# A change to a kernel

A Trainium2 kernel in Tile for eight cores. Each change is traced through the code before it is run; then its result is given, and at the end why.

## The inputs

From the reference program:

~~~python
D_MODEL = 1024
BATCH = 1
SEQ = 128
DEPTH = 1
DEC_BATCH = 1
DEC_SEQ = 512
PAST_LEN = 128
GRID_W = 64
D_HYENA = 1024
N_HEADS = 16
HEAD_DIM = 64
D_ATTN = N_HEADS * HEAD_DIM
WIN_ROWS_MAX = 8
WIN_COLS = 16
FILTER_EMB = 33
FILTER_BANDS = (FILTER_EMB - 1) // 2
FILTER_HIDDEN = 64
DECAY_TARGET = 1e-2
FAST_DECAY_PCT = 0.3
SLOW_DECAY_PCT = 1.5
MIN_DECAY = math.log(DECAY_TARGET) / SLOW_DECAY_PCT
MAX_DECAY = math.log(DECAY_TARGET) / FAST_DECAY_PCT
DECAY_SHIFT = 0.05
LN_EPS = 1e-5
ALPHA = (2.0 * DEPTH) ** 0.25
BETA = (8.0 * DEPTH) ** -0.25
D_IN = 4 * D_HYENA + 4 * D_ATTN + 2 * D_MODEL
NEG_INF = -1e30
kernel_name = "hyena_natten_gated_deepnorm_step"
~~~

The reference program's inputs, by name, type and shape, before any split over the cores:

~~~text
x_prompt: bfloat16 [1, 128, 1024]
x_sample: bfloat16 [1, 512, 1024]
c: bfloat16 [1, 1024]
cache_k: bfloat16 [1, 1, 128, 16, 64]
cache_v: bfloat16 [1, 1, 128, 16, 64]
c_ctx: bfloat16 [1024]
w_ada: bfloat16 [1, 1024, 3072]
b_ada: bfloat16 [1, 3072]
w_in: bfloat16 [1, 1024, 10240]
conv_w: bfloat16 [1, 3, 3072]
conv_b: bfloat16 [1, 3072]
filt_w1: bfloat16 [1, 33, 64]
filt_b1: bfloat16 [1, 64]
filt_w2: bfloat16 [1, 64, 64]
filt_b2: bfloat16 [1, 64]
filt_w3: bfloat16 [1, 64, 2048]
filt_freq: bfloat16 [1, 2, 64]
hyena_d: bfloat16 [1, 1024]
rpb: bfloat16 [1, 16, 15, 31]
w_bh: bfloat16 [1, 1024, 1024]
w_ba: bfloat16 [1, 1024, 1024]
w_out: bfloat16 [1, 1024, 1024]
ln_g: bfloat16 [1, 1024]
ln_b: bfloat16 [1, 1024]
~~~

## The kernel

This version passes the check below.

~~~python
import math
import ml_dtypes
import numpy as np
import concourse.bass as bass
from concourse import mybir
BF = mybir.dt.bfloat16
F32 = mybir.dt.float32
ACT = mybir.ActivationFunctionType
ALU = mybir.AluOpType
AX = mybir.AxisListType
MESH = ("core_a", "core_b", "hbm")
GROUPS = [list(range(8))]
NEG = -1e30
ALPHA = 2.0 ** 0.25
LN_EPS = 1e-5
BANDS = 16
def input_shard_spec():
    return {
        "cache_k": (None, None, None, MESH, None),
        "cache_v": (None, None, None, MESH, None),
        "rpb": (None, MESH, None, None),
        "hyena_d": (None, MESH),
        "c": (None, MESH),
        "c_ctx": (MESH,),
        "w_ada": (None, MESH, None),
    }
def bf(a):
    return np.ascontiguousarray(np.asarray(a, np.float64).astype(np.float32).astype(ml_dtypes.bfloat16))
def zfeat(L):
    t = np.linspace(0.0, 1.0, L).astype(np.float32).astype(np.float64)[:, None]
    bands = np.linspace(1e-4, BANDS - 1, BANDS).astype(np.float32).astype(np.float64)[None]
    w = 2.0 * math.pi * np.arange(L, dtype=np.float64)[:, None] / L
    return np.concatenate([t, np.cos(bands * w), -np.sin(bands * w)], axis=-1)
def make_consts():
    zs, zp = zfeat(512), zfeat(128)
    z = np.concatenate([zs[0::2], zs[1::2], zp], 0).T
    hi = bf(z).astype(np.float64)
    zc = bf(np.concatenate([hi, z - hi], 0).reshape(66, 8, 80).transpose(1, 0, 2).reshape(528, 80))
    deltas = np.abs(np.linspace(math.log(1e-2) / 1.5, math.log(1e-2) / 0.3, 1024))
    ts, tp = np.linspace(0, 1, 512), np.linspace(0, 1, 128)
    dec = np.concatenate(
        [
            (np.exp(-np.concatenate([ts[0::2], ts[1::2]])[:, None] * deltas) + 0.05) * 2.0 ** -9,
            (np.exp(-tp[:, None] * deltas) + 0.05) * 2.0 ** -7,
        ],
        0,
    )
    dec = bf(dec.reshape(5, 128, 8, 128).transpose(2, 1, 0, 3).reshape(8 * 128, 640))
    f = np.arange(256)
    t = np.arange(256)
    th = math.pi / 1024
    te = np.outer(2 * t, 2 * f + 1) * th
    to = np.outer(2 * t + 1, 2 * f + 1) * th
    tile2 = lambda m: m.reshape(2, 128, 256).transpose(1, 0, 2).reshape(128, 512)
    fw = [tile2(m) for m in (np.cos(te), np.sin(te), np.cos(to), np.sin(to))]
    iv = [tile2(m) for m in (np.cos(te).T, np.sin(te).T)]
    a = np.outer(np.arange(128), 2 * np.arange(128) + 1) * (math.pi / 256)
    xp = [np.cos(a), np.sin(a), np.cos(a).T, np.sin(a).T]
    dft = bf(np.concatenate(fw + iv + xp, 1))
    q2 = np.arange(128) % 16
    qc = (15 - q2)[:, None]
    kc24, kc32 = np.arange(24)[None], np.arange(32)[None]
    inw = lambda kc, c0: np.where((kc >= c0) & (kc < c0 + 16), 0.0, NEG)
    m0 = inw(kc24, np.clip(qc - 8, 0, 48))
    m1 = inw(kc32, qc)
    m3 = inw(kc24 + 40, np.clip(48 + qc - 8, 0, 48))
    misc = bf(np.concatenate([np.eye(128), np.eye(128)[::-1], m0, m1, m3], 1))
    return zc, dec, dft, misc
def kernel(tc, ins, outs):
    nc = tc.nc
    zc_np, dec_np, dft_np, misc_np = make_consts()
    zc_d = nc.inline_tensor(zc_np, name="zc_const")
    dec_d = nc.inline_tensor(dec_np, name="dec_const")
    dft_d = nc.inline_tensor(dft_np, name="dft_const")
    misc_d = nc.inline_tensor(misc_np, name="misc_const")
    pad_d = nc.inline_tensor(np.zeros((1, 128), ml_dtypes.bfloat16), name="pad_const")
    w_in = ins["w_in"][0].rearrange("(k p) c -> p k c", p=128)
    x_p, x_s = ins["x_prompt"][0], ins["x_sample"][0]
    PE, AC, DV = mybir.EngineType.PE, mybir.EngineType.Activation, mybir.EngineType.DVE
    sync, vec, act, pool = nc.sync, nc.vector, nc.scalar, nc.gpsimd
    from contextlib import ExitStack
    with ExitStack() as es:
        sb = es.enter_context(tc.sbuf_pool(name="sb", bufs=1))
        wk = es.enter_context(tc.sbuf_pool(name="wk", bufs=3))
        dr = es.enter_context(tc.tile_pool(name="dr", bufs=1, space=bass.MemoryType.DRAM))
        pp = es.enter_context(tc.psum_pool(name="pp", bufs=1))
        NB = dict(mm=2, S=2, T=1, O=1, d=2)
        def bank(tag, dt=F32):
            return pp.tile([128, 512 if dt == F32 else 1024], dt, tag=tag, bufs=NB[tag], name="ps_" + tag)
        def mm(out, lhsT, rhs, start, stop):
            nc.tensor.matmul(out, lhsT, rhs, start=start, stop=stop)
        def tt(eng, out, a, b, op):
            eng.tensor_tensor(out=out, in0=a, in1=b, op=op)
        def ts(eng, out, a, s1, s2, op0, op1):
            eng.tensor_scalar(out=out, in0=a, scalar1=s1, scalar2=s2, op0=op0, op1=op1)
        def stt(out, a, s, b, op0, op1):
            vec.scalar_tensor_tensor(out=out, in0=a, scalar=s, in1=b, op0=op0, op1=op1)
        def ftile(name):
            return wk.tile([128, 640], F32, tag="f", bufs=5, name=name)
        cond = sb.tile([128, 2], BF, name="cond")
        wada = sb.tile([128, 16, 128], BF, name="wada")
        wadg = sb.tile([128, 8, 128], BF, name="wadg")
        misc = sb.tile([128, 336], BF, name="misc")
        ident, antid = misc[:, 0:128], misc[:, 128:256]
        masks = misc[:, 256:336]
        rowb = sb.tile([24, 128], BF, name="rowb")
        rowf = sb.tile([8, 128], BF, name="rowf")
        rowc = sb.tile([16, 128], BF, name="rowc")
        zc = sb.tile([66, 80], BF, name="zc")
        w1d = sb.tile([66, 128], BF, name="w1d")
        w2d = sb.tile([128, 64], BF, name="w2d")
        xin = sb.tile([128, 5, 1024], BF, name="xin")
        warmz = sb.tile([128, 512], BF, name="warmz")
        modl = sb.tile([128, 32], F32, name="modl")
        modlg = sb.tile([128, 16], F32, name="modlg")
        vec.memset(warmz[:], 0.0)
        vec.memset(rowf[:], 0.0)
        vec.memset(rowc[:], 0.0)
        wa = ins["w_ada"][0].rearrange("p (j c) -> p j c", c=128)
        xsr = x_s.rearrange("(n p) d -> p n d", p=128)
        warm = sb.tile([80, 1], F32, name="warm")
        act.activation(warm[:], warmz[0:80, 0:1], ACT.Silu)
        act.dma_start(out=cond[:, 0:1], in_=ins["c"][0].rearrange("(p o) -> p o", o=1))
        sync.dma_start(out=wada[:], in_=wa[:, 0:16])
        sync.dma_start(out=cond[:, 1:2], in_=ins["c_ctx"][:].rearrange("(p o) -> p o", o=1))
        act.dma_start(out=misc[:], in_=misc_d[:, :])
        act.dma_start(out=rowb[:], in_=ins["b_ada"][0].rearrange("(j c) -> j c", c=128))
        ppid = pool.partition_id()
        pool.dma_start(out=zc[:], in_=zc_d[bass.ds(ppid * 66, 66), :])
        w1s, w2s = ins["filt_w1"][0], ins["filt_w2"][0]
        pool.dma_start(out=w1d[:, 0:64], in_=bass.AP(w1s.tensor, w1s.offset, [[0, 2], [64, 33], [1, 64]]))
        pool.dma_start(out=rowf[0:1, 0:64], in_=ins["filt_b1"][:, :])
        pool.dma_start(out=rowf[1:2, 0:64], in_=ins["filt_b2"][:, :])
        pool.dma_start(out=rowf[2:4, 0:64], in_=ins["filt_freq"][0])
        pool.dma_start(out=w2d[:], in_=bass.AP(w2s.tensor, w2s.offset, [[0, 2], [64, 64], [1, 64]]))
        for n in range(4):
            sync.dma_start(out=xin[:, n], in_=xsr[:, n])
        sync.dma_start(out=xin[:, 4], in_=x_p)
        pid = sync.partition_id()
        pcol = pid * 128
        win = sb.tile([128, 10, 8, 128], BF, name="win", tag="win")
        SEC = dict(v=0, x1=1, x0=2, gh=3, q=4, k=5, vv=6, ga=7, mh=8, ma=9)
        def load_w(*names):
            for n in names:
                s = SEC[n]
                sync.dma_start(out=win[:, s], in_=w_in[:, :, bass.ds(pcol + s * 1024, 128)])
        csil = sb.tile([128, 2], BF, name="csil")
        def mod_partial(out, w, n):
            ps = bank("d")
            for j in range(n):
                mm(ps[:, 2 * j : 2 * j + 2], w[:, j, :], csil[:], True, True)
            vec.tensor_copy(out=out[:], in_=ps[:, 0 : 2 * n])
        def gather(dst, src, kind="repeat"):
            pat = "R p f -> S p R f" if kind == "repeat" else "R P S F -> S P R F"
            with tc.collective(replica_groups=GROUPS, shared_outs=[dst], sems=1) as cc:
                (recv,) = cc.sems
                inc = cc.remote_dma_broadcast_einops(dst, src, remote_sem=recv, **{kind: pat})
                cc.wait_inc(recv, inc, acquire=[dst])
        es.enter_context(tc.manual_schedule(engines={PE, AC, DV}))
        for i in range(7):
            mm(bank("mm")[:, :], warmz[:, 0:128], warmz[:], True, True)
        act.activation(csil[:], cond[:], ACT.Silu)
        mod_partial(modl, wada, 16)
        modp = sb.tile([128, 8, 32], F32, name="modp")
        modpg = sb.tile([128, 8, 16], F32, name="modpg")
        gather(modp[:], modl[:])
        mark = dr.tile([1, 2], F32, name="mark")
        sync.dma_start(out=mark[:], in_=modl[0:1, 0:2])
        load_w("v", "x1")
        sync.dma_start(
            out=rowc[0:9, :], in_=ins["conv_w"][0].rearrange("k (s c) -> (k s) c", s=3)[:, bass.ds(pcol, 128)]
        )
        sync.dma_start(
            out=rowc[9:12, :], in_=ins["conv_b"][0].rearrange("(s c) -> s c", s=3)[:, bass.ds(pcol, 128)]
        )
        sync.dma_start(out=rowc[12:13, :], in_=ins["hyena_d"][:, :])
        rp = dr.tile([1, 1184], BF, name="rp")
        sync.dma_start(out=rp[:, 0:64], in_=pad_d[:, 0:64])
        sync.dma_start(out=rp[:, 64 : 64 + 930], in_=ins["rpb"][:, :, :, :].rearrange("o h a b -> o (h a b)"))
        sync.dma_start(out=rp[:, 994:1122], in_=pad_d[:, :])
        load_w("q", "k")
        sync.dma_start(out=wadg[:], in_=wa[:, 16:24])
        load_w("vv", "ga")
        brow = sb.tile([128, 2, 256], BF, name="brow")
        rpa = rp[:]
        for r in range(8):
            src = bass.AP(rpa.tensor, rpa.offset + 64 - 8 + r * 31, [[1, 16], [465, 2], [1, 256]])
            sync.dma_start(out=brow[16 * r : 16 * r + 16, :, :], in_=src)
        ck = sb.tile([128, 128], BF, name="ck")
        cv = sb.tile([128, 128], BF, name="cv")
        sync.dma_start(out=ck[:], in_=ins["cache_k"][0, 0].rearrange("t h d -> t (h d)"))
        sync.dma_start(out=cv[:], in_=ins["cache_v"][0, 0].rearrange("t h d -> t (h d)"))
        load_w("x0")
        w3 = sb.tile([64, 2, 128], BF, name="w3")
        sync.dma_start(
            out=w3[:], in_=ins["filt_w3"][0].rearrange("h (s c) -> h s c", s=2)[:, :, bass.ds(pcol, 128)]
        )
        dec = sb.tile([128, 5, 128], BF, name="dec")
        sync.dma_start(out=dec[:], in_=dec_d[bass.ds(pcol, 128), :].rearrange("p (n c) -> p n c", n=5))
        dft = sb.tile([128, 3584], BF, name="dft")
        sync.dma_start(out=dft[:], in_=dft_d[:, :])
        load_w("gh", "mh", "ma")
        wbh = sb.tile([128, 8, 1024], BF, name="wbh")
        wba = sb.tile([128, 8, 1024], BF, name="wba")
        wout = sb.tile([128, 8, 1024], BF, name="wout")
        xres = sb.tile([80, 1024], BF, name="xres")
        lng = sb.tile([80, 2, 1024], BF, name="lng")
        def load_b(t, n):
            src = ins[n][0].rearrange("(k p) c -> p k c", p=128)
            for i in range(4):
                sync.dma_start(out=t[:, 2 * i : 2 * i + 2], in_=src[:, 2 * i : 2 * i + 2])
        load_b(wbh, "w_bh")
        load_b(wba, "w_ba")
        sync.dma_start(out=xres[0:64, :], in_=x_s[bass.ds(pid * 64, 64), :])
        sync.dma_start(out=xres[64:80, :], in_=x_p[bass.ds(pid * 16, 16), :])
        load_b(wout, "w_out")
        for i, n in enumerate(("ln_g", "ln_b")):
            row = ins[n][:, :]
            sync.dma_start(out=lng[:, i], in_=bass.AP(row.tensor, row.offset, [[0, 80], [1, 1024]]))
        hT = sb.tile([128, 8, 640], BF, name="hT")
        def x_tile(n, eng):
            ps = bank(("mm", "mm", "S", "S", "O")[n], BF)
            for k in range(8):
                nc.tensor.transpose(ps[:, k * 128 : k * 128 + 128], xin[:, n, k * 128 : k * 128 + 128], ident)
            o, i = hT[:, :, n * 128 : n * 128 + 128], ps[:].rearrange("p (k t) -> p k t", k=8)
            if eng is act:
                act.copy(out=o, in_=i)
            else:
                vec.tensor_copy(out=o, in_=i)
        colb = sb.tile([128, 24], F32, name="colb")
        ps = bank("T", BF)
        nc.tensor.transpose(ps[:, 0:24], rowb[:], ident[0:24, 0:24])
        vec.tensor_copy(out=colb[:], in_=ps[:, 0:24])
        ts(vec, colb[:, 8:16], colb[:, 8:16], 1.0, 0.0, ALU.add, ALU.add)
        MAGIC = 1.5 * 2.0 ** 23
        colf = sb.tile([128, 8], F32, name="colf")
        fsc = sb.tile([128, 2], F32, name="fsc")
        s1 = sb.tile([128, 80], F32, name="s1")
        hl = sb.tile([128, 80], BF, name="hl")
        hfl = sb.tile([64, 80], BF, name="hfl")
        hf = sb.tile([64, 8, 80], BF, name="hf")
        def sin_layer(P, lhsT, rhs, layer, out):
            uu = wk.tile([128, 80], F32, tag="mlp", bufs=2, name="mlp_u")
            kk = wk.tile([128, 80], F32, tag="mlp", bufs=2, name="mlp_k")
            ps = bank("d")
            mm(ps[0:P, 0:80], lhsT, rhs, True, True)
            col = lambda t: t[0:P, layer : layer + 1]
            ts(vec, uu[0:P], ps[0:P, 0:80], col(colf), col(fsc), ALU.add, ALU.mult)
            ts(vec, kk[0:P], uu[0:P], MAGIC, MAGIC, ALU.add, ALU.subtract)
            tt(vec, uu[0:P], uu[0:P], kk[0:P], ALU.subtract)
            act.activation(out, uu[0:P], ACT.Sin, scale=6.283185)
        for n, eng in enumerate((act, vec, act, vec, act)):
            x_tile(n, eng)
        mod = sb.tile([128, 24, 2], F32, name="mod")
        def mod_sum(part, j0, n):
            vec.tensor_reduce(
                out=mod[:, j0 : j0 + n].rearrange("p j t -> p (j t)"), in_=part[:].rearrange("p r f -> p f r"),
                axis=AX.X, op=ALU.add,
            )
            tt(vec, mod[:, j0 : j0 + n], mod[:, j0 : j0 + n], colb[:, j0 : j0 + n, None].broadcast_to([128, n, 2]), ALU.add)
        mod_sum(modp, 0, 16)
        for k in range(8):
            sl = slice(0, 512)
            ts(vec, hT[:, k, sl], hT[:, k, sl], mod[:, 8 + k, 0:1], mod[:, k, 0:1], ALU.mult, ALU.add)
            sl = slice(512, 640)
            act.activation(hT[:, k, sl], hT[:, k, sl], ACT.Identity, scale=mod[:, 8 + k, 1:2], bias=mod[:, k, 1:2])
        def project(name, parts, tags=("mm", "d")):
            s = SEC[name]
            a = bank(tags[0])
            for k in range(8):
                mm(a[:, :], win[:, s, k, :], hT[:, k, 0:512], k == 0, k == 7)
                if parts and k % 2 == 1 and k < 7:
                    yield None
            b = bank(tags[1])
            for k in range(8):
                mm(b[:, 0:128], win[:, s, k, :], hT[:, k, 512:640], k == 0, k == 7)
            yield a, b
        def now(name, *tags):
            for r in project(name, 0, tags or ("mm", "d")):
                pass
            return r
        colc = sb.tile([128, 16], F32, name="colc")
        cwc = lambda tap, s: colc[:, 3 * tap + s : 3 * tap + s + 1]
        cbc = lambda s: colc[:, 9 + s : 10 + s]
        dcol = colc[:, 12:13]
        def conv(name, s, ab):
            a, b = ab
            t1 = ftile("cv1")
            o = sb.tile([128, 640], BF, name="cv_" + name)
            pieces = ((a, 0, 512), (b, 512, 128))
            for ps, o0, n in pieces:
                act.activation(t1[:, o0 : o0 + n], ps[:, 0:n], ACT.Identity, bias=cbc(s), scale=cwc(1, s))
            for ps, o0, n in pieces:
                stt(t1[:, o0 + 1 : o0 + n], ps[:, 0 : n - 1], cwc(0, s), t1[:, o0 + 1 : o0 + n], ALU.mult, ALU.add)
                stt(o[:, o0 : o0 + n - 1], ps[:, 1:n], cwc(2, s), t1[:, o0 : o0 + n - 1], ALU.mult, ALU.add)
            pool.tensor_copy(
                out=o[:].rearrange("p (n c) -> p n c", c=128)[:, 3:5, 127:128],
                in_=t1[:].rearrange("p (n c) -> p n c", c=128)[:, 3:5, 127:128],
            )
            return o
        qT = sb.tile([128, 640], BF, name="qT")
        kT = sb.tile([128, 640], BF, name="kT")
        vT = sb.tile([128, 512], BF, name="vT")
        vt = sb.tile([128, 5, 128], BF, name="vt")
        kv = sb.tile([128, 2, 128], BF, name="kv")
        kvall = sb.tile([128, 8, 256], BF, name="kvall", tag="kvall")
        bias = sb.tile([128, 2, 640], BF, name="bias")
        ckT = sb.tile([128, 128], BF, name="ckT")
        gate_a = sb.tile([128, 640], BF, name="gate_a")
        gate_h = sb.tile([128, 640], BF, name="gate_h")
        send_a = sb.tile([128, 8, 80], BF, name="send_a")
        send_h = sb.tile([128, 8, 80], BF, name="send_h")
        send_m = sb.tile([128, 2, 8, 80], BF, name="send_m")
        recv_a = sb.tile([128, 8, 80], BF, name="recv_a")
        recv_h = sb.tile([128, 8, 80], BF, name="recv_h")
        recv_m = sb.tile([128, 2, 8, 80], BF, name="recv_m")
        gsel = sb.tile([128, 8, 80], BF, name="gsel")
        G = sb.tile([80, 1024], F32, name="G")
        eps = sb.tile([80, 1], F32, name="eps")
        def key_order(out, ps):
            v = ps[:].rearrange("p (r c) -> p r c", c=64)
            vec.tensor_copy(
                out=out[:, 64:448].rearrange("p (b r c) -> p b r c", b=3, r=8),
                in_=v[:, :, 8:56].rearrange("p r (b c) -> p b r c", b=3),
            )
            for o, c0 in ((0, 0), (448, 56)):
                act.copy(out=out[:, o : o + 64].rearrange("p (r c) -> p r c", r=8), in_=v[:, :, c0 : c0 + 8])
        def silu_gate(out, ab):
            a, b = ab
            th = ftile("th")
            for ps, o0, n in ((a, 0, 512), (b, 512, 128)):
                act.activation(th[:, o0 : o0 + n], ps[:, 0:n], ACT.Tanh, scale=0.5)
            for ps, o0, n in ((a, 0, 512), (b, 512, 128)):
                stt(out[:, o0 : o0 + n], th[:, o0 : o0 + n], 1.0, ps[:, 0:n], ALU.add, ALU.mult)
        ab_v = now("v", "mm", "d")
        ps = bank("T", BF)
        nc.tensor.transpose(ps[:, 0:16], rowc[:], ident[0:16, 0:16])
        vec.tensor_copy(out=colc[:], in_=ps[:, 0:16])
        vh = conv("v", 0, ab_v)
        vec.tensor_copy(out=rowf[:, 64:128], in_=rowf[:, 0:64])
        vec.tensor_copy(out=w1d[:, 64:128], in_=w1d[:, 0:64])
        ps = bank("T", BF)
        nc.tensor.transpose(ps[:, 0:8], rowf[:], ident[0:8, 0:8])
        vec.tensor_copy(out=colf[:], in_=ps[:, 0:8])
        ts(vec, fsc[:], colf[:, 2:4], 1.0 / (2 * math.pi), 0.0, ALU.mult, ALU.add)
        ab_x1 = now("x1", "mm", "O")
        sin_layer(128, w1d[:], zc[:], 0, s1[:])
        x1 = conv("x1", 1, ab_x1)
        vec.tensor_copy(out=hl[:], in_=s1[:])
        tt(vec, hl[64:128], s1[64:128], hl[64:128], ALU.subtract)
        u = sb.tile([128, 640], BF, name="u")
        a, b = now("q", "S", "d")
        sin_layer(64, w2d[:], hl[:], 1, hfl[:])
        act.activation(warm[:], warmz[0:80, 0:1], ACT.Tanh)
        gather(hf[:], hfl[:])
        hfv = hf[:].rearrange("p r c -> p (r c)")
        act.activation(
            qT[:, 0:512].rearrange("p (g r c) -> p g r c", g=4, r=8),
            a[:].rearrange("p (r g c) -> p g r c", r=8, g=4), ACT.Copy, scale=0.125,
        )
        act.activation(qT[:, 512:640], b[:, 0:128], ACT.Copy, scale=0.125)
        mod_partial(modlg, wadg, 8)
        gather(modpg[:], modlg[:])
        pool.memset(eps[:], LN_EPS)
        a, b = now("k", "S", "O")
        key_order(kT, a)
        act.copy(out=kT[:, 512:640], in_=b[:, 0:128])
        for h in range(2):
            for bo, w, ro, mo in (
                (0, 8, 8, 0), (64, 16, 16, 8), (192, 16, 0, 24), (320, 16, 16, 40), (448, 16, 0, 56), (576, 8, 16, 72),
            ):
                lo = max(ro - 8, 0)
                tt(
                    pool, bias[:, h, bo : bo + 8 * w].rearrange("p (r c) -> p r c", r=8),
                    brow[:, h, lo : lo + 248].rearrange("p (r c) -> p r c", c=31)[:, :, ro - lo : ro - lo + w],
                    masks[:, None, mo : mo + w].broadcast_to([128, 8, w]), ALU.add,
                )
        ps = bank("mm")
        for k in range(8):
            mm(ps[:, :], win[:, 6, k, :], hT[:, k, 0:512], k == 0, k == 7)
        key_order(vT, ps)
        ps = bank("d")
        for k in range(8):
            mm(ps[:, 0:256], hT[:, k, 512:640], win[:, 5:7, k, :], k == 0, k == 7)
        act.copy(out=kv[:].rearrange("p a c -> p (a c)"), in_=ps[:, 0:256])
        tt(vec, u[:], vh[:], x1[:], ALU.mult)
        ps = bank("O", BF)
        nc.tensor.transpose(ps[:, 0:128], ck[:], ident)
        act.copy(out=ckT[:], in_=ps[:, 0:128])
        ab_ga = now("ga", "mm", "d")
        ps = bank("O", BF)
        for i, (o, w) in enumerate(((64, 128), (192, 128), (320, 128), (0, 64), (448, 64))):
            nc.tensor.transpose(ps[0:w, i * 128 : i * 128 + 128], vT[:, o : o + w], ident)
        act.copy(out=vt[:, 0:3].rearrange("p a c -> p (a c)"), in_=ps[:, 0:384])
        act.copy(out=vt[0:64, 3:5].rearrange("p a c -> p (a c)"), in_=ps[0:64, 384:640])
        gather(kvall[:], kv[:].rearrange("p a c -> p (a c)"))
        for i in range(2):
            sync.dma_start(
                out=outs[2 + i][0, 0].rearrange("t h d -> t (h d)").rearrange("t (r c) -> t r c", r=8),
                in_=kvall[:, :, i * 128 : i * 128 + 128],
            )
        silu_gate(gate_a, ab_ga)
        FW = dft[:, 0:2048].rearrange("p (m k f) -> p m k f", m=4, k=2)
        IV = dft[:, 2048:3072].rearrange("p (m k t) -> p m k t", m=2, k=2)
        XP = dft[:, 3072:3584].rearrange("p (m f) -> p m f", m=4)
        H = sb.tile([128, 2, 2, 2, 128], BF, name="H")
        Hp = sb.tile([128, 2, 128], BF, name="Hp")
        U = sb.tile([128, 2, 2, 2, 128], BF, name="U")
        Up = sb.tile([128, 2, 128], BF, name="Up")
        pq = sb.tile([128, 5, 2, 128], BF, name="pq")
        uT = sb.tile([128, 5, 128], BF, name="uT")
        wpq = sb.tile([64, 3, 128], BF, name="wpq")
        hfz = sb.tile([64, 2, 128], BF, name="hfz")
        flat = lambda t, i: t[:, i].rearrange("p a b c -> p (a b c)")
        def half_transform(par, rhs):
            ps = bank("d")
            for cs in range(2):
                for ft in range(2):
                    o = ps[:, (cs * 2 + ft) * 128 : (cs * 2 + ft) * 128 + 128]
                    for kt in range(2):
                        mm(o, FW[:, 2 * par + cs, kt, ft * 128 : ft * 128 + 128], rhs(2 * par + kt, cs), kt == 0, kt == 1)
            return ps
        def transform(out, outp, rhs):
            e = ftile("tre")
            ps = half_transform(0, rhs)
            act.copy(out=e[:, 0:512], in_=ps[:])
            yield
            ps = half_transform(1, rhs)
            tt(vec, flat(out, 0), e[:, 0:512], ps[:], ALU.add)
            tt(vec, flat(out, 1), e[:, 0:512], ps[:], ALU.subtract)
            yield
            ps = bank("d")
            for cs in range(2):
                mm(ps[:, cs * 128 : cs * 128 + 128], XP[:, cs], rhs(4, cs), True, True)
            act.copy(out=outp[:].rearrange("p a c -> p (a c)"), in_=ps[:, 0:256])
            yield
        def hyena():
            pool.memset(hfz[:], 0.0)
            pool.tensor_copy(out=hfz[:, 0, 0:1], in_=hfv[:, 0:1])
            pool.tensor_copy(out=hfz[:, 1, 0:1], in_=hfv[:, 512:513])
            tt(pool, wpq[:, 0], w3[:, 0], w3[:, 1], ALU.add)
            tt(pool, wpq[:, 1], w3[:, 0], w3[:, 1], ALU.subtract)
            ts(pool, wpq[:, 2], w3[:, 1], -1.0, 0.0, ALU.mult, ALU.add)
            ps = bank("d", BF)
            for n in range(4):
                par, kt = n // 2, n % 2
                nc.tensor.transpose(
                    ps[:, n * 128 : n * 128 + 128],
                    u[:, 0:512].rearrange("p (t e) -> p t e", e=2)[:, kt * 128 : kt * 128 + 128, par], ident,
                )
            nc.tensor.transpose(ps[:, 512:640], u[:, 512:640], ident)
            act.copy(out=uT[:].rearrange("p a c -> p (a c)"), in_=ps[:, 0:640])
            yield
            for ns in ((0, 1), (2, 3), (4,)):
                ps = bank("d")
                for i, n in enumerate(ns):
                    z = {0: 0, 4: 1}.get(n)
                    o = 256 * i
                    mm(ps[:, o : o + 256], hfv[:, n * 128 : n * 128 + 128], wpq[:, 0:2].rearrange("p s c -> p (s c)"), True, z is None)
                    if z is not None:
                        mm(ps[:, o : o + 128], hfz[:, z], wpq[:, 2], False, True)
                w = len(ns)
                tt(
                    vec, pq[:, ns[0] : ns[0] + w], ps[:, 0 : 256 * w].rearrange("p (n s c) -> p n s c", n=w, s=2),
                    dec[:, ns[0] : ns[0] + w, None, :].broadcast_to([128, w, 2, 128]), ALU.mult,
                )
                yield
            yield from transform(U, Up, lambda n, cs: uT[:, n])
            yield from transform(H, Hp, lambda n, cs: pq[:, n, cs])
        def cmul(eng, out, A0, B0, A1, B1, op, shape, tag):
            t0 = wk.tile(shape, BF, tag=tag, bufs=4, name=tag)
            t1 = wk.tile(shape, BF, tag=tag, bufs=4, name=tag)
            tt(eng, t0[:], A0, B0, ALU.mult)
            tt(eng, t1[:], A1, B1, ALU.mult)
            tt(eng, out, t0[:], t1[:], op)
        Y = sb.tile([128, 2, 2, 2, 128], BF, name="Y")
        Yp = sb.tile([128, 2, 128], BF, name="Yp")
        def spectrum():
            AB = sb.tile([128, 2, 2, 2, 128], BF, name="AB")
            sh = [128, 2, 2, 128]
            cmul(pool, AB[:, :, 1], U[:, :, 0], H[:, :, 1], U[:, :, 1], H[:, :, 0], ALU.add, sh, "cm")
            cmul(vec, AB[:, :, 0], U[:, :, 0], H[:, :, 0], U[:, :, 1], H[:, :, 1], ALU.subtract, sh, "cm")
            yield
            sp = [128, 128]
            tt(vec, Y[:, 0, 0], AB[:, 0, 0], AB[:, 1, 0], ALU.add)
            tt(vec, Y[:, 1, 0], AB[:, 0, 0], AB[:, 1, 0], ALU.subtract)
            cmul(vec, Yp[:, 0], Up[:, 0], Hp[:, 0], Up[:, 1], Hp[:, 1], ALU.subtract, sp, "cmp")
            cmul(pool, Yp[:, 1], Up[:, 0], Hp[:, 1], Up[:, 1], Hp[:, 0], ALU.add, sp, "cmp")
            yield
            tt(vec, Y[:, 0, 1], AB[:, 0, 1], AB[:, 1, 1], ALU.add)
            tt(vec, Y[:, 1, 1], AB[:, 0, 1], AB[:, 1, 1], ALU.subtract)
            yield
        yh = ftile("yh")
        def inverse():
            ps = bank("d")
            for par in range(2):
                o = ps[:, par * 256 : par * 256 + 256]
                i = 0
                for ri in range(2):
                    for ft in range(2):
                        mm(o, Y[:, par, ri, ft], IV[:, ri, ft] if par == 0 else FW[:, 2 + ri, ft], i == 0, i == 3)
                        i += 1
            stt(
                yh[:, 0:512].rearrange("p (t e) -> p e t", e=2), u[:, 0:512].rearrange("p (t e) -> p e t", e=2),
                dcol, ps[:].rearrange("p (e t) -> p e t", e=2), ALU.mult, ALU.add,
            )
            stt(
                send_h[:, :, 0:64], yh[:, 0:512].rearrange("p (s c) -> p s c", s=8), 0.5,
                gate_h[:, 0:512].rearrange("p (s c) -> p s c", s=8), ALU.mult, ALU.mult,
            )
            yield
            ps = bank("d")
            for ri in range(2):
                mm(ps[:, 0:128], Yp[:, ri], XP[:, 2 + ri], ri == 0, ri == 1)
            stt(yh[:, 512:640], u[:, 512:640], dcol, ps[:, 0:128], ALU.mult, ALU.add)
            stt(
                send_h[:, :, 64:80], yh[:, 512:640].rearrange("p (s c) -> p s c", s=8), 0.5,
                gate_h[:, 512:640].rearrange("p (s c) -> p s c", s=8), ALU.mult, ALU.mult,
            )
            gather(recv_h[:], send_h[:], "rearrange")
            yield
        st = {}
        def fillers(*names):
            for name in names:
                for r in project(name, 4):
                    if r is None:
                        yield
                if name == "x0":
                    st["x0"] = conv("x0", 2, r)
                elif name == "gh":
                    silu_gate(gate_h, r)
                    tt(vec, gate_h[:], gate_h[:], st["x0"][:], ALU.mult)
                else:
                    j = ("mh", "ma").index(name)
                    a, b = r
                    act.activation(
                        send_m[:, j, :, 0:64], a[:].rearrange("p (s c) -> p s c", s=8), ACT.Tanh, scale=0.5
                    )
                    act.activation(
                        send_m[:, j, :, 64:80], b[:, 0:128].rearrange("p (s c) -> p s c", s=8), ACT.Tanh, scale=0.5
                    )
                    gather(recv_m[:, j], send_m[:, j], "rearrange")
                yield
        A_, B_, C_, U0, U7 = (vt[:, i] for i in range(5))
        WIN = (
            (0, 192, 0, [(64, 128, A_), (192, 128, cv), (0, 64, U0)]),
            (64, 256, 192, [(0, 128, A_), (128, 128, B_), (256, 128, cv)]),
            (192, 256, 192, [(0, 128, B_), (128, 128, C_), (256, 128, cv)]),
            (320, 192, 448, [(0, 128, C_), (192, 128, cv), (128, 64, U7)]),
        )
        tiles = [(g, h) for g in (4, 0, 1, 2, 3) for h in range(2)]
        def scores(i):
            g, h = tiles[i]
            S = bank("S")
            hs = slice(64 * h, 64 * h + 64)
            if g == 4:
                nk = 128
                mm(S[:, 0:128], qT[hs, 512:640], kT[hs, 512:640], True, True)
            else:
                k0, n, b0, _ = WIN[g]
                q = qT[hs, g * 128 : g * 128 + 128]
                nk = n + 128
                mm(S[:, 0:n], q, kT[hs, k0 : k0 + n], True, False)
                mm(S[:, 0:n], antid, bias[:, h, b0 : b0 + n], False, True)
                mm(S[:, n:nk], q, ckT[hs], True, True)
            nmx = wk.tile([128, 1], F32, tag="nmx", name="nmx")
            vec.tensor_reduce(out=nmx[:], in_=S[:, 0:nk], axis=AX.X, op=ALU.max, negate=True)
            P = wk.tile([128, 384], BF, tag="P", bufs=4, name="P")
            rs = wk.tile([128, 1], F32, tag="rs", bufs=4, name="rs")
            act.activation(P[:, 0:nk], S[:, 0:nk], ACT.Exp, bias=nmx[:], accum_out=rs[:])
            st[i] = [P, rs, nk]
        def norm(i):
            P, rs, nk = st[i]
            ri = wk.tile([128, 1], F32, tag="ri", name="ri")
            vec.reciprocal(out=ri[:], in_=rs[:])
            ts(vec, P[:, 0:nk], P[:, 0:nk], ri[:], 0.0, ALU.mult, ALU.add)
        def chunks_of(i):
            g, _ = tiles[i]
            return [(0, 128, kv[:, 1])] if g == 4 else WIN[g][3]
        def flip(i):
            P, _, _ = st[i]
            ch = chunks_of(i)
            T = bank("T", BF)
            for j, (c, n, _) in enumerate(ch):
                nc.tensor.transpose(T[0:n, j * 128 : j * 128 + 128], P[:, c : c + n], ident)
            PT = wk.tile([128, 3, 128], BF, tag="PT", name="PT")
            nf = sum(1 for c in ch if c[1] == 128)
            act.copy(out=PT[:, 0:nf].rearrange("p a c -> p (a c)"), in_=T[:, 0 : nf * 128])
            if nf < len(ch):
                act.copy(out=PT[0:64, nf], in_=T[0:64, nf * 128 : nf * 128 + 128])
            st[i].append(PT)
        def values(i):
            g, h = tiles[i]
            PT = st[i][3]
            if h == 0:
                st["O"] = bank("O")
            O = st["O"]
            ch = chunks_of(i)
            for j, (_, n, vs) in enumerate(ch):
                mm(O[64 * h : 64 * h + 64, 0:128], vs[0:n, 64 * h : 64 * h + 64], PT[0:n, j], j == 0, j == len(ch) - 1)
            if h == 1:
                if g == 4:
                    o, gt = send_a[:, :, 64:80], gate_a[:, 512:640].rearrange("p (r c) -> p r c", r=8)
                else:
                    o = send_a[:, :, 16 * g : 16 * g + 16]
                    gt = gate_a[:, 0:512].rearrange("p (r c) -> p r c", r=8)[:, :, 16 * g : 16 * g + 16]
                stt(o, O[:, 0:128].rearrange("p (r c) -> p r c", r=8), 0.5, gt, ALU.mult, ALU.mult)
        def rows():
            mod_sum(modpg, 16, 8)
            pool.tensor_copy(out=gsel[:, :, 0:64], in_=mod[:, 16:24, 0:1].broadcast_to([128, 8, 64]))
            pool.tensor_copy(out=gsel[:, :, 64:80], in_=mod[:, 16:24, 1:2].broadcast_to([128, 8, 16]))
            yield
            for c in range(2):
                ps = bank("d")
                for k in range(4):
                    mm(ps[0:80, k * 128 : k * 128 + 128], gsel[:, c * 4 + k], ident, True, True)
                act.activation(G[:, c * 512 : c * 512 + 512], ps[0:80, :], ACT.Copy, scale=0.5)
                yield
        def chain(*gens):
            for gen in gens:
                yield from gen()
        extra = chain(hyena, spectrum, inverse)
        fill = chain(lambda: fillers("x0", "gh"), rows, lambda: fillers("mh", "ma"))
        def work():
            yield next(fill)
            yield next(fill)
            while True:
                a, b = next(extra, 0), next(fill, 0)
                if a == 0 and b == 0:
                    return
                yield
                yield
        todo = work()
        nt = len(tiles)
        spent, total = 0, 38
        slots = 3 * (nt + 3)
        def step(slot):
            nonlocal spent
            while spent * slots < total * (slot + 1):
                spent += 1
                next(todo, None)
        for i in range(nt + 3):
            if i < nt:
                scores(i)
            if 1 <= i <= nt:
                norm(i - 1)
            step(3 * i)
            if 2 <= i <= nt + 1:
                flip(i - 2)
            step(3 * i + 1)
            if i >= 3:
                values(i - 3)
            step(3 * i + 2)
        gather(recv_a[:], send_a[:], "rearrange")
        for _ in todo:
            pass
        mT = sb.tile([128, 8, 80], BF, name="mT")
        th_ = sb.tile([128, 8, 80], F32, name="th_")
        tmp = sb.tile([128, 8, 80], F32, name="tmp")
        for w, rv, j, tag in ((wbh, recv_h, 0, "mm"), (wba, recv_a, 1, "S")):
            for jg in range(2):
                pa = bank(tag)
                for jj in range(4):
                    jc = jg * 4 + jj
                    for R in range(8):
                        mm(pa[:, jj * 80 : jj * 80 + 80], w[:, R, jc * 128 : jc * 128 + 128], rv[:, R], R == 0, R == 7)
                sl = slice(jg * 4, jg * 4 + 4)
                stt(
                    (th_, tmp)[j][:, sl], recv_m[:, j, sl], 1.0, pa[:, 0:320].rearrange("p (j t) -> p j t", j=4),
                    ALU.add, ALU.mult,
                )
                if j:
                    tt(vec, mT[:, sl], tmp[:, sl], th_[:, sl], ALU.add)
        r = sb.tile([80, 1024], F32, name="r", tag="kvall")
        bst = sb.tile([80, 3, 6], F32, name="bst")
        pieces = ((0, 512, "d"), (512, 256, "T"), (768, 256, "O"))
        for i, (c0, n, tag) in enumerate(pieces):
            sl = slice(c0, c0 + n)
            po = bank(tag)
            for jc in range(8):
                mm(po[0:80, 0:n], mT[:, jc], wout[:, jc, sl], jc == 0, jc == 7)
            tt(vec, r[:, sl], po[0:80, 0:n], G[:, sl], ALU.mult)
            stt(r[:, sl], xres[:, sl], ALPHA, r[:, sl], ALU.mult, ALU.add)
            vec.bn_stats(out=bst[:, i], in_=r[:, sl])
        act.activation(warm[:], eps[:], ACT.Sqrt)
        mv = sb.tile([80, 2], F32, name="mv")
        vec.bn_aggr(out=mv[:], in_=bst[:])
        rstd = sb.tile([80, 2], F32, name="rstd")
        act.activation(rstd[:, 0:1], mv[:, 1:2], ACT.Sqrt, bias=eps[:])
        vec.reciprocal(out=rstd[:, 0:1], in_=rstd[:, 0:1])
        stt(rstd[:, 1:2], mv[:, 0:1], -1.0, rstd[:, 0:1], ALU.mult, ALU.mult)
        y = sb.tile([80, 2, 512], BF, name="y")
        h0, h1 = slice(0, 512), slice(512, 1024)
        act.activation(y[:, 1], r[:, h1], ACT.Identity, scale=rstd[:, 0:1], bias=rstd[:, 1:2])
        ts(vec, y[:, 0], r[:, h0], rstd[:, 0:1], rstd[:, 1:2], ALU.mult, ALU.add)
        yall = sb.tile([80, 2, 8, 512], BF, name="yall", tag="win")
        for c, sl in ((0, h0), (1, h1)):
            tt(vec, y[:, c], y[:, c], lng[:, 0, sl], ALU.mult)
            tt(vec, y[:, c], y[:, c], lng[:, 1, sl], ALU.add)
            gather(yall[:, c], y[:, c])
            sync.dma_start(out=outs[1][0].rearrange("(r p) d -> p r d", p=64)[:, :, sl], in_=yall[0:64, c])
            act.dma_start(out=outs[0][0].rearrange("(r p) d -> p r d", p=16)[:, :, sl], in_=yall[64:80, c])
~~~

## The check

Each version is built for the chip and then run in the instruction-level simulator with its race detector on. The run must end, and the outputs must be finite and agree with the reference within bounds. A version can fail by a data race, a semaphore race, a deadlock, NaN or inf, wrong values, a read of memory that it has not written, or a refusal by the build. The simulator fills memory that was never written with NaN and refuses most reads of bytes that still belong to an earlier tile. Tile gives a tile its slot at its first write; tiles of one tag take their slots in the order in which the code first writes them, while other ready work may be reordered; a deadlock over slots is found when the kernel is built.

## Change 1, to the kernel above

~~~diff
--- before.py
+++ after.py
@@ -3,6 +3,7 @@
 import numpy as np
 import concourse.bass as bass
 from concourse import mybir
+from concourse.replica_groups import get_cc_xor_peer_info
 BF = mybir.dt.bfloat16
 F32 = mybir.dt.float32
 ACT = mybir.ActivationFunctionType
@@ -697,6 +698,26 @@
         for c, sl in ((0, h0), (1, h1)):
             tt(vec, y[:, c], y[:, c], lng[:, 0, sl], ALU.mult)
             tt(vec, y[:, c], y[:, c], lng[:, 1, sl], ALU.add)
-            gather(yall[:, c], y[:, c])
-            sync.dma_start(out=outs[1][0].rearrange("(r p) d -> p r d", p=64)[:, :, sl], in_=yall[0:64, c])
-            act.dma_start(out=outs[0][0].rearrange("(r p) d -> p r d", p=16)[:, :, sl], in_=yall[64:80, c])
+        with tc.collective(replica_groups=GROUPS, shared_outs=[yall[:]], sems=2) as cc:
+            for arm in tc.SwitchCoreId([mybir.EngineType.Pool]):
+                rank = arm.logical % 8
+                if rank:
+                    to = get_cc_xor_peer_info(arm.logical, rank, node_id_4=arm.node_id_4)
+                    for c in range(2):
+                        cc.remote_dma(
+                            yall[:, c, rank], y[:, c], remote_sem=cc.sems[c], pid=to.peer_pid,
+                            routing_id=to.peer_routing_id, dma_engine_mask=to.peer_dma_mask,
+                        )
+                else:
+                    cc.wait_entry_barrier(synchronizes=[yall[:]])
+                    senders = [get_cc_xor_peer_info(arm.logical + r, r, node_id_4=arm.node_id_4) for r in range(1, 8)]
+                    inc = sum(bin(s.peer_dma_mask).count("1") for s in senders)
+                    for c in range(2):
+                        cc.wait_inc(cc.sems[c], inc, acquire=[yall[:, c]])
+        for c, sl in ((0, h0), (1, h1)):
+            o1 = outs[1][0].rearrange("(r p) d -> p r d", p=64)
+            o0 = outs[0][0].rearrange("(r p) d -> p r d", p=16)
+            act.dma_start(out=o1[:, 0, sl], in_=y[0:64, c])
+            act.dma_start(out=o0[:, 0, sl], in_=y[64:80, c])
+            sync.dma_start(out=o1[:, 1:8, sl], in_=yall[0:64, c, 1:8])
+            act.dma_start(out=o0[:, 1:8, sl], in_=yall[64:80, c, 1:8])
~~~

### Trace

1. The diff, hunk by hunk.
 - Import hunk: adds `get_cc_xor_peer_info`; no buffer is touched.
 - Final loop: the two `gather(yall[:, c], y[:, c])` calls and their two output DMAs per trip are removed. The multiply and add on `y[:, c]` stay.
 - New collective: `shared_outs=[yall[:]]`, `sems=2`, one arm per core on Pool. It touches `y` (`[80, 2, 512]` BF) as source and `yall` (`[80, 2, 8, 512]` BF, tag `win`) as destination.
 - New output loop: for each c, two `act.dma_start` calls from `y` into row block 0, then one `sync` and one `act` DMA from `yall[..., c, 1:8]` into row blocks 1 to 7.

2. Removed block and its waits. Each old `gather` ran on every core: `remote_dma_broadcast_einops` with the pattern `R p f -> S p R f`, then `cc.wait_inc(recv, inc, acquire=[dst])`. Every core S therefore received all eight blocks R and waited for them, and its output DMAs then read a full `yall[:, c]`. The block and its wait leave together, so no wait is stranded. The new arms must supply the same bytes on every core that later reads `yall`.

3. The sending arms. `rank = arm.logical % 8`; with `if rank:` true, `to = get_cc_xor_peer_info(arm.logical, rank, ...)`.
 - First trip: rank 1 has peer 1 xor 1 = 0, and the destinations are `yall[:, 0, 1]` and `yall[:, 1, 1]`.
 - Middle: rank 4 has peer 4 xor 4 = 0, slot 4.
 - Last: rank 7 has peer 7 xor 7 = 0, slot 7.
 
 Source `y[:, c]` is [80, 512], and destination `yall[:, c, rank]` is [80, 512]. The shapes agree, the slots are distinct, and index 7 lies inside extent 8. All fourteen writes land in core 0. No arm addresses cores 1 to 7.

4. Semaphores. Do the two halves fill each other's counts? `remote_sem=cc.sems[c]` keeps c = 0 and c = 1 apart, and core 0 waits on each for `inc`. With `arm.logical` at 0 for the first group, the senders are looked up as (1, 1), (2, 2) up to (7, 7), the same arguments that the sending arms use with their own node bit. `inc` is the sum of the bits in their masks. The Trainium skill (DMA: Bandwidth & Descriptors) says that each participating engine's last descriptor adds one after that engine's data, which fits a count of mask bits. Whether `remote_dma` adds exactly one per mask bit is in the helper's body, which is left out. The printed lines show no mismatch, and no two transfer groups share one semaphore.

5. Entry ordering. May a sender overwrite core 0's `win` while core 0 still projects from it? `yall` has `tag="win"` in a pool with `bufs=1`, so it takes the slot of `win`. Only arm 0 writes `cc.wait_entry_barrier(synchronizes=[yall[:]])`; the senders carry no such line. Whether `remote_dma` itself waits for the ready signals is left out. The old broadcast also showed no explicit barrier. No verdict can rest on this.

6. Lifetime of `y`. Writers are `act.activation(y[:, 1], ...)`, `ts(vec, y[:, 0], ...)` and the two `tt(vec, ...)` lines in the first loop. Readers are the remote DMAs and the new `act.dma_start` calls. Nothing writes `y` after that loop, and these DMA reads of `y` in SBUF are harmless beside each other. The DMA reads depend on the last `tt`, a dependency that Tile tracks. This closes.

7. Operand legality and space. The slot of `win` is 10 × 8 × 128 × 2 = 20480 bytes per partition, and `yall` needs 2 × 8 × 512 × 2 = 16384, so it fits as before. `o1[:, 0, sl]` is [64, 512] against `y[0:64, c]`; `o0[:, 0, sl]` is [16, 512] against `y[64:80, c]`. `o1[:, 1:8, sl]` is [64, 7, 512] against `yall[0:64, c, 1:8]`; `o0[:, 1:8, sl]` is [16, 7, 512] against `yall[64:80, c, 1:8]`. Partition starts 0 and 64 are ordinary DMA starts, dtypes are unchanged, and no PSUM is read. Nothing for the build to refuse shows here.

8. Core 0's output. Block 0 comes from its own `y`. Row block r is `yall[:, c, r]` for r = 1 to 7, sent by rank r after its last `tt` and awaited in the arm with `acquire=[yall[:, c]]`. Row r × 64 + p of the sample output and r × 16 + p of the prompt output match `xres`, which was loaded from `pid * 64` and `pid * 16`. Core 0 writes correct results.

9. Cores 1 to 7. The output loop stands outside the `SwitchCoreId` arms and outside any test of rank, so every core runs it. Who writes `yall[0:64, 0, 1:8]` on core 3 before its `sync.dma_start`? No local instruction writes `yall`: the only names it appears under are its `tile()` call, the collective, and the DMAs that read it. Remotely, step 3 shows peer 0 for every sender, so nothing reaches core 3. Its sending arm also contains no `wait_inc`. The read therefore finds unwritten bytes of `yall`.

10. What those bytes are. `yall` overlays the first 16384 bytes per partition of the `win` slot, which is sections 0 to 7 of `win` at 2048 bytes each. For c = 0, slots 1 to 7 span bytes 1024 to 8192, holding half of section `v` and then `x1`, `x0` and `gh`. For c = 1 they span 9216 to 16384, holding half of `q`, then `k`, `vv` and `ga`. All of these were filled by `load_w`. So the read is of another tile's data and not of NaN. Could `shared_outs=[yall[:]]` excuse it? It declares the buffer as an output of the collective, which gives the scheduler a writer, but on seven cores no transfer puts data there. A declaration moves no bytes.

11. Consequence if that read were let through. Cores 1 to 7 would store weights into blocks 1 to 7, and also their own `y` into block 0: `o1[:, 0, sl]` on core 3 would receive rank 3's rows where rank 0's belong. Those values are finite and wrong. The passing kernel gave every core the complete output. Whether the comparison covers every core's copy is not in the printed lines; the stale read precedes any comparison.

12. Weighing. Core 0 traces clean, and shapes, space and the two counts show no contradiction. The entry barrier and the increment per engine remain unseen. The certain fault on every schedule is step 9: seven cores read `yall` blocks that nobody wrote there, in a slot last filled by `win`. Wrong values on those cores come second, at the comparison. A pass would need both the stale read and those seven outputs to go unexamined. The forecast is a read of another tile's data.

Verdict before the run: it reads memory that it has not written, or goes out of bounds (chance of passing: 24 in 100).

### Result

The version read memory that it had not written, or went out of bounds.

~~~text
concourse.bass_interp.WorkerFailure: Worker process crashed during simulation: 2 (exit code 1), 8 (exit code 1)
Worker 2 raised RuntimeError: Attempt to read data for sbuf tensor yall_1222 (id: 158) accessed memory that's potentially conflicting with
- win_144 (line 142, id: 21)
(The other workers' errors are in this exception's `raised`, and on stderr.)
~~~

## Why change 1 failed

Another version passed the same check. Against the failing version:

~~~diff
--- before.py
+++ after.py
@@ -695,6 +695,8 @@
         act.activation(y[:, 1], r[:, h1], ACT.Identity, scale=rstd[:, 0:1], bias=rstd[:, 1:2])
         ts(vec, y[:, 0], r[:, h0], rstd[:, 0:1], rstd[:, 1:2], ALU.mult, ALU.add)
         yall = sb.tile([80, 2, 8, 512], BF, name="yall", tag="win")
+        for c in range(2):
+            pool.memset(yall[:, c], 0.0)
         for c, sl in ((0, h0), (1, h1)):
             tt(vec, y[:, c], y[:, c], lng[:, 0, sl], ALU.mult)
             tt(vec, y[:, c], y[:, c], lng[:, 1, sl], ALU.add)
~~~

The output loop after the collective runs on every core, but data arrives only on core 0: each sending arm names peer `arm.logical` xor `rank`, which is 0 for ranks 1 to 7. On cores 1 to 7 nothing writes `yall` before `sync.dma_start(out=o1[:, 1:8, sl], in_=yall[0:64, c, 1:8])` and its `act` twin. `yall` has `tag="win"` with `bufs=1`, so those bytes still hold `win`, the conflict that the message names. The rule is the check's stated refusal of bytes belonging to an earlier tile. The message does not name the reading DMA or map workers to cores; a core other than 0 is likely. `cc.wait_inc` cannot help there: it only declares a count, and the join merely pads the other arms.

In the passing kernel, `gather` pushed all eight blocks to every core.

The repair, `pool.memset(yall[:, c], 0.0)`, gives the tile a local write on every core. It silences the check: cores 1 to 7 still store zeros in blocks 1 to 7 and their own `y` in block 0. That this passes shows their copies are not judged, while core 0 receives real rows. On a chip (not run) the stale read would put weights into those seven copies, by the code; core 0's output would likely be unharmed.

The trace in hindsight. The forecast was right. Step 9 decided it, and step 10 correctly recounted which `win` sections lie under the read.

Step 8: "awaited in the arm" is false: `wait_inc` executes nothing there; core 0's output DMAs after the join carry the wait, for the largest count over the arms.

Step 12: "Wrong values on those cores come second, at the comparison" is false: the passing version keeps step 11's fault, with zeros instead of weights, and the comparison accepts it. That settles step 11's doubt about which copies are compared.

Steps 4 and 5 rested on left-out bodies, the mask count and the senders' entry ordering; the other version's pass shows no objection to either in the simulator, and settles nothing about a chip.

To carry over. When an all-core gather becomes a gather to one core, check on each other core who writes the destination before every read that remains outside the rank test, above all when the tile reuses an earlier tile's slot.
